# A change to a kernel

A Trainium2 kernel in raw Bass. Each change is traced through the code before it is run; then its result is given, and at the end why.

## The inputs

From the reference program:

~~~python
D_MODEL = 2048
BATCH = 1
SEQ = 256
DEPTH = 1
DEC_BATCH = 8
DEC_SEQ = 1
PAST_LEN = 2048
PAGE_SIZE = 128
HEAD_DIM = 128
H_DN = 8
H_MOBA = 8
W_DN = H_DN * HEAD_DIM
W_MOBA = H_MOBA * HEAD_DIM
W_MIX = W_DN + W_MOBA
CONV_W = 4
CONV_CH = 3 * W_DN
DN_CHUNK = 64
MOBA_BLOCK = 256
MOBA_TOPK = 3
MOBA_Q_CHUNK = 16
N_BUCKETS = 32
MAX_DISTANCE = 128
N_MEM = 256
H_X = 4
W_X = H_X * HEAD_DIM
D_FF = -(-(8 * D_MODEL) // (3 * 256)) * 256
ALPHA = (2 * DEPTH) ** 0.25
BETA_INIT = (8 * DEPTH) ** -0.25
LN_EPS = 1e-5
RMS_EPS = 1e-6
L2_EPS = 1e-6
OFF_ZA = 3 * W_DN
OFF_BA = 4 * W_DN
OFF_AA = OFF_BA + H_DN
OFF_QB = OFF_AA + H_DN
OFF_KB = OFF_QB + W_MOBA
OFF_VB = OFF_KB + W_MOBA
W_IN_COLS = OFF_VB + W_MOBA
kernel_name = 'hybrid_gdn_moba_decoder_step'
~~~

The reference program's inputs, by name, type and shape:

~~~text
x_prompt: float32 [1, 256, 2048]
x_sample: float32 [8, 1, 2048]
cache_k: float32 [1, 160, 128, 8, 128]
cache_v: float32 [1, 160, 128, 8, 128]
cache_mem_k: float32 [1, 8, 256, 4, 128]
cache_mem_v: float32 [1, 8, 256, 4, 128]
state_dn: float32 [1, 8, 8, 128, 128]
state_conv: float32 [1, 8, 3, 3072]
page_table: int32 [8, 16]
mem_prompt: float32 [1, 256, 2048]
w_in: float32 [1, 2048, 7184]
dn_conv_w: float32 [1, 4, 3072]
dn_a_log: float32 [1, 8]
dn_dt_bias: float32 [1, 8]
dn_norm_w: float32 [1, 128]
w_out: float32 [1, 2048, 2048]
rel_bias: float32 [32, 8]
x_wq: float32 [1, 2048, 512]
x_wkv: float32 [1, 2048, 1024]
x_wo: float32 [1, 512, 2048]
ffn_w1: float32 [1, 2048, 11264]
ffn_w2: float32 [1, 5632, 2048]
ln_g: float32 [1, 3, 2048]
ln_b: float32 [1, 3, 2048]
~~~

## The kernel

This version passes the check below. Parts that the changes do not touch are left out, as marked.

~~~python
from contextlib import ExitStack
import math
import numpy as np
import concourse.bass as bass
from concourse import mybir
F32 = mybir.dt.float32
F32R = mybir.dt.float32r
I32 = mybir.dt.int32
U32 = mybir.dt.uint32
ACT = mybir.ActivationFunctionType
ALU = mybir.AluOpType
AXX = mybir.AxisListType.X
# ... lines 13 to 19 left out
H = 8
# ... lines 21 to 35 left out
CONV_ROWS = NSAMP * (CONV_W - 1) * 24
# ... lines 37 to 91 left out
def wait(eng, steps, name, i=0):
    eng.wait_ge(steps.sem, steps.at(name, i))
def build(nc, a, o):
    ctx = ExitStack()
    with ctx:
# ... lines 97 to 100 left out
        def steps(name, names, start=0):
            return Steps(sem(name), names, start)
# ... lines 103 to 160 left out
        sc = small(CONV_ROWS)
        sc_v = sc.rearrange("p (b j c) -> p j c b", b=NSAMP, j=3)
# ... lines 163 to 236 left out
        acc2 = sb("acc2", [P, T])
        sX = ExitStack()
        xq = sb("xq", [P, HX, T], stack=sX)
        xk = sb("xk", [P, NSAMP, HX, N_MEM], stack=sX)
        mem_h = sb("mem_h", [P, KC, N_MEM], F32R, sX)
        with ExitStack() as staged:
            mem_in = sb("mem_in", [P, KC, N_MEM], stack=staged)
        mem_l = sb("mem_l", [P, KC, N_MEM], F32R, sX)
        mem_k = sb("mem_k", [P, HX, N_MEM], stack=sX)
        mem_v = sb("mem_v", [P, 2, HX * P], stack=sX)
        xqz = sb("xqz", [P, NSAMP * HX * 32], stack=sX)[:]
        sX.close()
        spare = C[:, _C["levels"][0]:]
        at = 0
        def room(width, rows_=P):
            nonlocal at
            at += width
            return spare[0:rows_, at - width:at]
        xpz = room(2 * NSAMP * HX * 8).rearrange("p (t b h c) -> p t b h c", t=2, b=NSAMP, h=HX)
        xp_stat = room(6 * HX).rearrange("p (s n) -> p s n", s=3)
        xs_stat = room(3)
        xprob = acc2[:, 0:N_MEM]
        xo_rows = room(4 * P, 8)
        def xv(b):
            return xk[:, b].rearrange("p h n -> p (h n)").rearrange("p (t h n) -> p t h n", t=2, h=HX)
        assert at <= C_COLS - _C["levels"][0]
        xt_flat = xt[:].rearrange("p k n -> p (k n)")
        xatt_p, xatt_pt = xt_flat[:, 0:2048], xt_flat[:, 2048:4096]
        sF = ExitStack()
        gh = sb("gh", [P, KC, T], F32R, sF)
        gl = sb("gl", [P, KC, T], F32R, sF)
        sg = sb("sg", [P, T], stack=sF)
        gu = sb("gu", [P, 2, T], stack=sF)
        state = sb("state", [P, 2, H, P], stack=sF)
        ub = sb("ub", [P, 2, H, P], stack=sF)
        rx = sb("rx", [P, 2, 5, T + 8], F32R, sF)
        wgb = sb("wgb", [P, 8, 2], stack=sF)
        tw = sb("tw", [P, 2, T], stack=sF)
        fsum = sb("fsum", [P, 4, T], stack=sF)
        sF.close()
        psum_g = ctx.enter_context(nc.psum_tensor("psum_g", [P, 2, 512], F32))
        M = ctx.enter_context(nc.psum_tensor("M", [P, 6, 512], F32))
        d_const, d_tabs, d_small, d_ab = (sem(n) for n in ("d_const", "d_tabs", "d_small", "d_ab"))
        d_x = [sem(f"d_x{g}") for g in range(PARTS)]
        d_w, d_v, d_y = ([sem(f"{n}{g}") for g in range(PARTS - 1)] for n in ("d_w", "d_v", "d_y"))
        d_eye = sem("d_eye")
        d_mem, mem_out = sem("d_mem"), sem("mem_out")
        raw_full = [sem(f"raw_full{s}") for s in range(2)]
        hi_done, raw_used, mm_done, psum_free = (sem(n) for n in ("hi_done", "raw_used", "mm_done", "psum_free"))
        gr_done = sem("gr_done")
        conv_kept = sem("conv_kept")
        s_out = sem("s_out")
        s_pe = steps("s_pe", ["ab", "abt", "cum", "gr"])
        s_act = steps("s_act", [f"{n}{g}" for g in range(PARTS) for n in ("hx", "hw", "hv")] + ["h2", "abt", "beta", "exp", "ln1", "ea", "ngc", "eg", "dtot", "kdec",
            "sdec", "sbeta", "beta2", "ghc", "ptab", "gr", "brow"])
        s_dve = steps("s_dve", [f"{n}{g}" for g in range(PARTS) for n in ("lx", "lw", "lv")] + ["l2", "sel1", "sel2", "sel", "ab", "y", "mn", "sp", "g", "gsp", "bsp", "tot", "bdec",
            "cv0", "cv1", "cv1a", "cv2", "cv2a"])
        s_pool = steps("s_pool", ["ab0", "neg", "relr"])
        q_pool, q_dve = (steps(f"q_{e}", [name]) for e, name in (("pool", "clear"), ("dve", "spread")))
        a_pe = steps("a_pe", ["norm"])
        a_act = steps("a_act", ["silu_qk", "silu_s", "silu_v", "square", "log", "rsq"])
        a_dve = steps("a_dve", [f"t{k}{s}" for s in range(3) for k in range(4)] + ["smp"])
        a_nrm = steps("a_nrm", ["q", "k"])
        a_pool = steps("a_pool", ["edge"])
        n_act, n_pe, n_dve = (steps(f"n_{e}", names) for e, names in (("act", ["sq", "log", "rsq"]), ("pe", ["sum"]),
                                                                    ("dve", ["q", "k"])))
        se_act = steps("se_act", ["rows0"])
        se_dve = steps("se_dve", ["rows1", "gate", "best", "best_i", "best_f", "picked", "pick", "page_f", "wide"])
        d_ptab = sem("d_ptab")
        lv = range(LEVELS)
        b_pe = steps("b_pe", ["gcb", "kk", "kt", "qk", "vt"] + [f"{n}{l}" for l in lv[1:-1] for n in ("t1_", "xt_")] +
                     [f"{n}{LEVELS - 1}" for n in ("t1_", "yt_", "xt_")] + ["kc", "u0", "s1", "u1", "s2", "o", "rms"])
        b_act = steps("b_act", ["egb", "dec", "kcn", "u0", "s1", "u1", "sq", "oc", "log", "rsq"])
        b_dve = steps("b_dve", ["da", "qd", "at0", "rk", "kd", "qkd", "vb", "ct", "t1_0", "x_0", "y_1"] +
                      [n for l in lv[1:-2] for n in (f"t1_{l}", f"x_{l}", f"y_{l + 1}")] +
                      [f"t1_{LEVELS - 2}", f"x_{LEVELS - 2}", f"t1_{LEVELS - 1}", f"y_{LEVELS - 1}", "y_end", "sdec", "sf", "ow"])
        b_mask = steps("b_mask", ["tg"] + [f"cm{l}" for l in lv])
        e_pe = steps("e_pe", ["index", "own", "pt"])
        e_act = steps("e_act", ["exp", "pt"])
        e_dve = steps("e_dve", ["prod", "last", "c0", "index"] + [f"c{n}" for n in range(1, BLOCKS)] +
# ... lines 317 to 323 stand in the diff
        slope_in = [sem(f"slope_in{s}") for s in range(2)]
        v_full = [sem(f"v_full{s}") for s in range(3)]
        v_used, v_weights = sem("v_used"), sem("v_weights")
        d_state = [sem(f"d_state{s}") for s in range(2)]
        g_pe = steps("g_pe", ["kq", "rows0", "rows1", "turn"])
        g_act = steps("g_act", ["r0", "r1"])
        g_dve = steps("g_dve", ["kqp", "clear", "a", "k", "zk", "qk", "gq", "zq", "v0", "v1", "keep", "r0", "r1", "so"])
        w_pe = steps("w_pe", ["fold"])
        w_act = steps("w_act", ["rows"])
        w_dve = steps("w_dve", ["out"])
        u_out = sem("u_out")
        h_in, h_ub = ([sem(f"{n}{s}") for s in range(2)] for n in ("h_in", "h_ub"))
        h_out = [sem(f"h_out{s}") for s in range(2)]
        h_dve = steps("h_dve", ["g", "k", "s"])
        f_pe = steps("f_pe", ["rms", "read2", "read3"])
        f_act = steps("f_act", ["sq", "log", "rsq", "hi2", "hi3", "hi0", "hi1"])
        f_dve = steps("f_dve", ["ow", "lo2", "oz", "lo3", "lo0", "lo1"])
        k_full = [sem(f"k_full{s}") for s in range(K_RING)]
        k_used = sem("k_used")
        d_resid = sem("d_resid")
        sum_done, sq_made, sq_added = (sem(n) for n in ("sum_done", "sq_made", "sq_added"))
        SUMS, SQUARES = (0, 16, 16, 32), (0, 16, 16, 32)
        q4 = range(4)
        LN_PARTS = [slice(0, 2), slice(2, 4), slice(4, 8), slice(8, 12), slice(12, 14), slice(14, 16)]
        NG = len(LN_PARTS)
        ROUND = (0, None, 1)
        l_pe = steps("l_pe", ["sum", "var"])
        l_act = steps("l_act", ["log", "rstd"] + [f"{n}{g}" for g in range(NG) for n in "ah"])
        l_dve = steps("l_dve", ["mean", "msq", "var", "vmax", "c0", "c1", "n0", "n1", "c2", "n2", "c3", "n3", "c4", "n4", "c5", "n5"])
        l_lo = steps("l_lo", [f"lo{g}" for g in range(NG)])
        xk_full, xv_full = sem("xk_full"), [sem(f"xv_full{g}") for g in range(2)]
        m_act, m_dve = (steps(f"m_{e}", [f"{n}{g}" for g in range(PARTS)]) for e, n in (("act", "h"), ("dve", "l")))
        x_pool = steps("x_pool", ["zero"])
        x_pe = steps("x_pe", ["sc", "ss", "pt", "st", "v0", "out", "v1", "so", "half", "sum", "sq"])
        x_act = steps("x_act", ["exp", "sexp", "pt", "mv", "oh", "row0", "row1", "soh"])
        x_dve = steps("x_dve", ["qz", "mx", "smx", "rc", "src", "spn", "pn", "xpz", "mv", "ol", "row2", "row3", "sol"])
        r_act = steps("r_act", ["gb", "h0", "q0", "h1", "q1", "h2", "q2", "h3", "h4", "q3", "log", "rstd"])
        r_dve = steps("r_dve", ["gb", "l0", "l1", "half", "l2", "l3", "l4", "s1", "s2", "s3", "s4", "sum", "p1", "p2", "p3", "p4", "sq",
                                "mean", "msq", "var", "vmax"])
        gh_done, gl_done = sem("gh_done"), sem("gl_done")
        wg_done, fx_done, sg_done, gu_done = (sem(n) for n in ("wg_done", "fx_done", "sg_done", "gu_done"))
        ctr_done, scl_done, aff_done, up_done, low_done = (sem(n) for n in ("ctr_done", "scl_done", "aff_done", "up_done", "low_done"))
        y_ready, y_out = sem("y_ready"), sem("y_out")
        STAGES = {}
        at_unit = 0
        for name, n in (("q", 8), ("a", 32), ("b", 16), ("out", 16), ("wk", 4), ("xq", 4), ("wv", 4), ("xo", 4),
                        ("w1a", 32), ("w2a", 16), ("w1b", 32), ("w2b", 16), ("w1c", 24), ("w2c", 16)):
            STAGES[name] = (at_unit // 4, n // 4)
            at_unit += n
        UNITS = 4 * (STAGES["a"][1] + STAGES["b"][1])
        KEY_UNITS = 4 * STAGES["a"][1]
        PAIR_FIRST, PAIR_SPAN = 11, 8
        A_, B_, C_, D_ = 2, 3, 4, 5
        def pair_at(u):
            p, r = divmod(u - PAIR_FIRST, PAIR_SPAN)
            return (p, r) if 0 <= p < 4 else (-1, -1)
        def bank4(b):
            return M[:, b].rearrange("p (w n) -> p w n", n=P)
        def halves(b, second=0):
            return M[:, b, second * 256:second * 256 + 256].rearrange("p (h n) -> p h n", h=2)
        def flat4(x):
            return x.rearrange("p w n -> p (w n)")
        BURST_UNITS = sorted([u for u in range(KEY_UNITS) if u not in (5, 9)] + [18, 26])
        def bursts_at(u):
            return [j for j in range(KEY_UNITS) if BURST_UNITS[j] == u]
        def groups_at(u, end):
            group = 2 * (u - KEY_UNITS - 3) + end - 1
            return (group,) if 0 <= group < 16 else ()
        FIRST_HEAD = KEY_UNITS + 3
        FIRST_Z = KEY_UNITS + 8
        block = ctx.enter_context(nc.Block())
        def load_unit(sp, turn, u, src, nk=KC):
            sp.wait_ge(raw_used, turn * 4 + (u + 1))
            sp.dma_start(raw[:, u % 2, 0:nk], src).then_inc(raw_full[u % 2], 16)
        def upper(act, turn, u, nk=KC):
            act.wait_ge(raw_full[u % 2], turn * 32 + 16 * (u // 2 + 1))
            act.wait_ge(mm_done, turn * 4 + (u + 1))
            nc.scalar.copy(wh[:, u % 2, 0:nk], raw[:, u % 2, 0:nk]).then_inc(hi_done, 1)
        def lower(eng, turn, u, nk=KC):
            eng.wait_ge(hi_done, turn * 4 + (u + 1))
# ... lines 404 to 410 left out
        def products(pe, out, s, w_at, x_hi, x_lo, nk, before=lambda k: None, after=lambda k: None, done=None, order=(),
                     read=None, read_at=()):
# ... lines 413 to 488 left out
        def _(sp):
# ... lines 490 to 508 left out
            sp.dma_start(sc, a["state_conv_t"]).then_inc(d_tabs, 16)
# ... lines 510 to 704 left out
        def _(act):
# ... lines 706 to 844 left out
            def value_rows(j):
                wait(act, c_pe, "tv", j)
# ... lines 847 to 852 left out
            def turned(j):
                wait(act, c_pe, "tp", j)
# ... lines 855 to 1117 left out
        def _(dve):
# ... lines 1119 to 1380 left out
            def scores_max(j):
                wait(dve, c_pe, "sc", j)
# ... lines 1383 to 1396 left out
            def head_out(j):
                wait(dve, c_pe, "oo", j)
# ... lines 1399 to 1624 left out
            wait(dve, x_pe, "sc")
# ... lines 1626 to 1843 left out
        def _(pe):
# ... lines 1845 to 1960 left out
                elif s == 19:
                    wait(pe, b_dve, "y_end", p)
                    each(lambda h: col(A_, h), lambda h: rk[:, h], lambda h: yi[:, 2 * h + 1], range(2))
                    each(lambda h: col(A_, h, 256), lambda h: yi[:, 2 * h], lambda h: vb[:, 2 * h], range(2))
                elif s == 21:
                    wait(pe, b_act, "u0", p)
                    each(lambda h: col(B_, h), lambda h: kd[:, 2 * h], lambda h: uu[:, 2 * h], range(2))
                elif s == 23:
                    wait(pe, b_act, "s1", p)
                    for h in range(2):
                        nc.tensor.matmul(col(C_, h), yi[:, 2 * h + 1], vb[:, 2 * h + 1], start=True, stop=False)
                        last = nc.tensor.matmul(col(C_, h), kcn[:, h], s1[:, h], start=False, stop=True)
                    last.then_inc(b_pe.sem, 1)
                elif s == 25:
                    wait(pe, b_act, "u1", p)
                    each(lambda h: col(B_, h, 256), lambda h: kd[:, 2 * h + 1], lambda h: uu[:, 2 * h + 1], range(2))
                    for h in range(2):
                        nc.tensor.matmul(col(A_, 2 * h), uu[:, 2 * h], qkd[:, 2 * h], start=True, stop=True)
                        nc.tensor.matmul(col(A_, 2 * h + 1), uu[:, 2 * h + 1], qkd[:, 2 * h + 1], start=True, stop=False)
                        last = nc.tensor.matmul(col(A_, 2 * h + 1), s1[:, h], qd[:, h], start=False, stop=True)
                    last.then_inc(b_pe.sem, 1)
                elif s == 27:
                    wait(pe, b_act, "sq", p)
                    nc.tensor.matmul(M[:, C_], ones, flat4(at0), start=True, stop=True).then_inc(b_pe.sem, 1)
            def value_turn(j):
                pe.wait_ge(psum_free, 4 * turn + KEY_UNITS + j + 3)
                if j == 0:
                    wait(pe, a_act, "log", 7)
                else:
                    wait(pe, c_dve, "oo", j - 1)
                for t in range(2):
                    last = nc.tensor.transpose(M[:, D_, t * P:(t + 1) * P], kv[:, H + j, t * P:(t + 1) * P], ident)
                last.then_inc(c_pe.sem, 1)
            def head_scores(j):
                if j == 0:
                    wait(pe, n_act, "log")
                for t in range(2):
                    out = M[:, 1, P * t:P * t + P * (t + 1)]
                    last = nc.tensor.matmul(out, qb[:, j, t * P:(t + 1) * P], kv[:, j, 0:P * (t + 1)], start=True, stop=True)
                last.then_inc(c_pe.sem, 1)
            def head_turn(j):
                wait(pe, c_dve, "pr", j)
                for w in range(3):
                    last = nc.tensor.transpose(M[:, 1, w * P:(w + 1) * P], att_p[:, w * P:(w + 1) * P], ident)
                last.then_inc(c_pe.sem, 1)
            def head_values(j):
                wait(pe, c_act, "tp", j)
                nc.tensor.matmul(M[:, D_, 256:256 + P], vk_rows[:, 0], att_pt[:, 0], start=True, stop=True)
                nc.tensor.matmul(M[:, D_, 256 + P:512], vk_rows[:, 0], att_pt[:, 1], start=True, stop=False)
                nc.tensor.matmul(M[:, D_, 256 + P:512], vk_rows[:, 1], att_pt[:, 2], start=False, stop=True).then_inc(c_pe.sem, 1)
            def page_values(group):
                if group == 0:
                    pe.wait_ge(v_weights, 1)
                    wait(pe, e_act, "pt")
                elif group % 2 == 0:
                    wait(pe, w_act, "rows", group // 2 - 1)
                pe.wait_ge(v_full[group % 3], 48 * (group // 3 + 1))
                for d in range(TOPK):
                    for e_ in range(8):
                        rows = 32 * (e_ % 4)
                        last = nc.tensor.matmul(M[rows:rows + 4, 0, (group % 2) * P:(group % 2 + 1) * P],
                                                weights[d][:, group, e_], v_pages[3 * (group % 3) + d][:, e_ * P:(e_ + 1) * P],
                                                start=(d == 0 and e_ < 4), stop=(d == TOPK - 1 and e_ >= 4),
                                                skip_group_check=True)
                last.then_inc(v_used, 1)
            def state_rows(s):
                pe.wait_ge(d_state[s], 16 * 8)
                if s == 0:
                    wait(pe, g_dve, "keep")
                for h in range(H):
                    for g in range(4):
                        b = 4 * s + g
                        nc.tensor.matmul(M[32 * g:32 * g + 16, 2 + s, 0:P], zk[:, b, h], state_half(b, h // 4)[:, h % 4],
                                         start=(h == 0), stop=False, skip_group_check=True)
                for g in range(4):
                    last = nc.tensor.matmul(M[32 * g:32 * g + 16, 2 + s, 0:P], vz[:, 4 * s + g], ident, start=False, stop=True,
                                            skip_group_check=True)
                last.then_inc(g_pe.sem, 1)
            def beside(u, k):
                j = u - FIRST_HEAD
# ... lines 2041 to 2049 stand in the diff
                        wait(pe, se_act, "rows0")
                        wait(pe, se_dve, "wide")
                        for d in range(TOPK):
                            for g in range(4):
                                last = nc.tensor.matmul(M[32 * g:32 * g + 32, 0, 16 * d:16 * d + 16], wide[:, 32 * d:32 * d + 32],
                                                        ident[0:64, g:64:4], start=True, stop=True)
                        last.then_inc(e_pe.sem, 1)
                    elif u == KEY_UNITS + 2:
                        wait(pe, n_act, "sq")
                        nc.tensor.matmul(M[:, 1, 0:P], ones, smp_rs.rearrange("p c b -> p (c b)"), start=True,
                                         stop=True).then_inc(n_pe.sem, 1)
                elif k == 5:
                    if u == KEY_UNITS + 1:
                        wait(pe, e_dve, "index")
                        nc.tensor.matmul(M[0:64, 0, 448:449], prod.rearrange("p b h -> p (b h)"), ones[:, 0:1], start=True,
                                         stop=True).then_inc(e_pe.sem, 1)
                    elif 0 <= u - KEY_UNITS - 5 < NSAMP:
                        b = u - KEY_UNITS - 5
                        wait(pe, w_act, "rows", b)
                        if b == 0:
                            wait(pe, e_dve, "diag")
                            nc.tensor.matmul(M[:, 0, 320:384], const("ones", 64), own_diag, start=True, stop=True)
                        for s in range(2):
                            at_b = 256 + 8 * b + 4 * s
                            last = nc.tensor.matmul(M[:, 0, at_b:at_b + 4], v_rows[:, s], const("fold"), start=True, stop=True)
                        last.then_inc(w_pe.sem, 1)
                elif k == 7:
                    for group in groups_at(u, 0):
                        page_values(group)
                elif k == 9:
                    if u == KEY_UNITS + 3:
                        wait(pe, e_dve, "norm")
                        for e_ in range(8):
# ... lines 2083 to 2090 stand in the diff
                        nc.tensor.matmul(M[:, 4, 0:64], ones, dsm[:, 0].rearrange("p b h -> p (b h)"), start=True,
                                         stop=True).then_inc(g_pe.sem, 1)
                    elif u == UNITS - 3:
                        wait(pe, g_act, "r1")
                        wait(pe, g_dve, "r1")
                        for s in range(2):
                            last = nc.tensor.transpose(M[:, 4, s * P:(s + 1) * P], u_rows[:, s], ident)
                        last.then_inc(g_pe.sem, 1)
# ... lines 2099 to 2104 stand in the diff
                        nc.tensor.matmul(M[:, 4, 256:320], ones, f_tmp[:, 0].rearrange("p h b -> p (h b)"), start=True,
                                         stop=True).then_inc(f_pe.sem, 1)
            def behind(u):
                for j in bursts_at(u):
                    score(j // 4, j % 4)
                if u in (UNITS - 5, UNITS - 4):
                    state_rows(u - (UNITS - 5))
                for group in groups_at(u, 1):
                    page_values(group)
            mixed = tuple(range(8, KC)) + tuple(range(8))
            for u in range(UNITS):
                i = u // 4 - 1
                if 0 <= i < n and u % 4 == 2:
                    norms(i)
                if u == UNITS - 1:
                    unit(pe, turn, u, XH, XL, after=lambda k: beside(u, k), order=mixed, read=f_pe.sem, read_at=(11, 15))
                else:
                    unit(pe, turn, u, XH, XL, after=lambda k: beside(u, k))
                behind(u)
            def gathered(i, sums, squares):
                pe.wait_ge(sum_done, SUMS[i + 1])
                for j, x in enumerate(sums):
                    nc.tensor.matmul(M[:, 0, 0:T], ones, x, start=(j == 0), stop=False)
                pe.wait_ge(sq_added, SUMS[i + 1])
                for j, x in enumerate(squares):
                    nc.tensor.matmul(M[:, 1, 0:T], ones, x, start=(j == 0), stop=False)
            def last_sum(i, turn, units, x_last):
                pe.wait_ge(psum_free, 4 * turn + units + 2)
                for x in x_last:
                    last = nc.tensor.matmul(M[:, 0, 0:T], ones, x, start=False, stop=(x is x_last[-1]))
                last.then_inc(l_pe.sem, 1)
            def last_square(i, sq_last):
                pe.wait_ge(sq_made, SQUARES[i + 1])
                for x in sq_last:
                    last = nc.tensor.matmul(M[:, 1, 0:T], ones, x, start=False, stop=(x is sq_last[-1]))
                last.then_inc(l_pe.sem, 1)
            def normed(i):
                return lambda k: [wait(pe, l_lo, f"lo{g}", i) for g in range(NG) if LN_PARTS[g].start == k]
            turn, n = STAGES["out"]
            for u in range(4):
                unit(pe, turn, u, XH, XL, order=mixed,
                     before=lambda k: wait(pe, f_dve, f"lo{k // 4}") if u == 0 and k % 4 == 0 else None)
            with pe.Fori(1, n) as i:
                for u in range(4):
                    unit(pe, i + turn, u, XH, XL)
            gathered(0, [acc[:]], [acc2[:]])
            turn_out, (turn, n) = turn, STAGES["wk"]
            wait(pe, m_dve, f"l{PARTS - 1}")
            MH, ML = (lambda k: mem_h[:, k]), (lambda k: mem_l[:, k])
            def statistics(k):
                if k == 3:
                    last_sum(0, turn_out, 16, [xf[:, 15]])
                elif k == 7:
                    last_square(0, [xt[:, 1]])
            for u in range(4):
                unit(pe, turn, u, MH, ML, width=N_MEM, after=statistics if u == 0 else lambda k: None)
            turn, n = STAGES["xq"]
            for u in range(4):
                unit(pe, turn, u, XH, XL, before=normed(0) if u == 0 else lambda k: None)
            pe.wait_ge(psum_free, 4 * (turn + n) + 2)
            for h in range(HX):
                for t in range(2):
                    last = nc.tensor.matmul(M[:, h, t * 256:(t + 1) * 256], xq[:, h, t * P:(t + 1) * P], mem_k[:, h],
                                            start=True, stop=True)
            last.then_inc(x_pe.sem, 1)
            wait(pe, x_dve, "qz")
            pe.wait_ge(xk_full, 16 * NSAMP)
            for bh in range(2):
                for h in range(HX):
                    for g in range(4):
                        b = 4 * bh + g
                        at = (b * HX + h) * 32
                        last = nc.tensor.matmul(M[32 * g:32 * g + 32, 4, 0:N_MEM], xqz[:, at:at + 32], xk[:, b, h],
                                                start=(bh == 0 and h == 0), stop=(bh == 1 and h == HX - 1),
                                                skip_group_check=True)
            last.then_inc(x_pe.sem, 1)
            turn, n = STAGES["wv"]
            def memory_values(u):
                pe.wait_ge(raw_used, turn * 4 + (u + 3))
                w_at = lambda w, k: w[:, u % 2].rearrange("p (k c) n -> p k (c n)", c=4)[:, k]
# ... lines 2185 to 2343 left out
~~~

## The check

Each version is built for the chip and then run in the instruction-level simulator with its race detector on. The run must end, and the outputs must be finite and agree with the reference within bounds. A version can fail by a data race, a semaphore race, a deadlock, NaN or inf, wrong values, a read of memory that it has not written, or a refusal by the build. The simulator fills memory that was never written with NaN and refuses most reads of bytes that still belong to an earlier tile.

## Change 1, to the kernel above

~~~diff
--- before.py
+++ after.py
@@ -317,7 +317,7 @@
                       ["own", "max", "rsum", "norm", "diag", "pv"])
         e_pool = steps("e_pool", ["zp", "zk"])
         e_out = sem("e_out")
-        c_pe = steps("c_pe", ["tv", "sc", "tp", "oo"])
+        c_pe = steps("c_pe", ["sc", "tv", "tp", "oo"])
         c_act = steps("c_act", ["tv", "e", "tp"])
         c_dve = steps("c_dve", ["big", "mx", "rc", "pr", "oo"])
         z_act, z_dve = (steps(f"z_{e}", [name]) for e, name in (("act", "z"), ("dve", "oz")))
@@ -2041,9 +2041,9 @@
                 p, r = pair_at(u)
                 if k % 4 == 3 and 0 <= r < 7:
                     delta(p, 4 * r + k // 4)
-                if k == 3 and 0 <= j - 1 < H:
+                if k == 4 and 0 <= j - 1 < H:
                     head_turn(j - 1)
-                elif k == 6 and 0 <= j - 1 < H:
+                elif k == 8 and 0 <= j - 1 < H:
                     head_values(j - 1)
                 if k == 1:
                     if u == KEY_UNITS + 1:
@@ -2083,8 +2083,6 @@
                             last = nc.tensor.matmul(M[0:96, 0, 64 * e_:64 * e_ + 64], probs[:, e_:256 * TOPK:8], ident[0:64, 0:64],
                                                     start=True, stop=True)
                         last.then_inc(e_pe.sem, 1)
-                    if 0 <= j < H:
-                        value_turn(j)
                     if u == KEY_UNITS + 10:
                         wait(pe, g_dve, "kqp")
                         wait(pe, b_act, "rsq", 3)
@@ -2099,6 +2097,9 @@
                 elif k == 13:
                     if 0 <= j < H:
                         head_scores(j)
+                elif k == 14:
+                    if 0 <= j < H:
+                        value_turn(j)
                 elif k == 10:
                     if u == UNITS - 1:
                         wait(pe, f_act, "sq")
~~~

### Trace

1. Hunks in order.
- `c_pe` becomes `["sc", "tv", "tp", "oo"]`, which changes only the thresholds of two names.
- `head_turn(j - 1)` moves from k == 3 to k == 4 (bank 1), and `head_values(j - 1)` from k == 6 to k == 8 (bank D_ = 5, columns 256:512).
- `value_turn(j)` leaves k == 9.
- It reappears in a new `elif k == 14` branch, after `head_scores(j)` at k == 13 (bank 5, columns 0:256).

2. Constants. `STAGES["a"]` has 32 units, so KEY_UNITS = 32 and UNITS = 48. FIRST_HEAD = 35, so heads 0 to 7 start in units 35 to 42. KC = 2048/128 = 16, so k runs 0 to 15 and k == 14 exists. The new branch sits in the second if-chain; no printed earlier branch takes 14. The k == 4 and k == 8 tests are in their own chain, which hides nothing.

3. Does the semaphore count still name the right instruction? Steps are counted per head in list order. New issue order for head 0: sc at unit 35 k 13 (count 1), tv at k 14 (2), tp at unit 36 k 4 (3), oo at k 8 (4). Head 1 then gives sc 5 and tv 6 in unit 36. Head 7 ends with sc 29 and tv 30 in unit 42, and tp 31 and oo 32 in unit 43. `0 <= j - 1 < H` admits j = 8, so the tail is issued. List and issue order agree, and the consumers call `wait(act, c_pe, "tv", j)` and the like by name. The Trainium skill states that matmuls complete in program order, so the counts rise in that order.

4. Does head_scores(j) lose a wait it inherited? Formerly `wait(pe, c_dve, "oo", j - 1)` ran before it. It writes bank 1, columns 0:384. The earlier contents are the transposes of head_turn(j-1), read by ACT; `head_values(j-1)` at k 8 waits `c_act "tp"`, before k 13. The earlier scores were consumed before `c_dve "pr"`, awaited by head_turn. For j = 0, bank 1 held the n_pe sum, and `wait(pe, n_act, "log")` is still there. Keys and queries precede unit 32. Bank 1 is covered.

5. Is bank 5 safe for value_turn(j) at k 14? It still waits `c_dve "oo"`, j - 1, so the values of head j-1 have been read. Columns 0:256 were read by ACT in value_rows(j-1); `c_act` lists tv before tp, and head_values(j-1) waited tp. For j = 0 the `a_act "log"`, 7 wait travels with the function. The Trainium skill warns that different engines may not touch one bank and quadrant together; these waits separate the printed users of bank 5.

6. Does vk_rows survive? ACT rewrites it after tv j; PE read it in oo j-1, six positions earlier in the same unit. tv j completes after oo j-1, so ACT cannot overtake. att_pt is rewritten after tp j, also later than oo j-1.

7. Can head_scores before value_turn close a wait cycle? ACT's value_rows(j) holds ACT until k 14. `c_act` puts tv before e, so exp(j) starts after both sc and tv, and head_turn(j) stands in the next unit. Of the `c_pe` steps, DVE's `scores_max` needs sc only. No cycle arises within the head pipeline.

8. Which other PE waits now lie ahead of value_turn? At unit 42, k 9: `wait(pe, g_dve, "kqp")` and `wait(pe, b_act, "rsq", 3)`, formerly behind value_turn(7). If ACT placed rsq of pair 3 after value_rows(7), a cycle would exist. The rms matmul of pair 3 is step 27: p = 3 starts at unit 35, so r = 6, unit 41, k 15. Its input is ready before unit 42, well ahead of k 9. The ACT order is left out; the printed lines show no cycle.

9. The other waits crossed: `n_act "log"` for j = 0, whose sum was issued in unit 34; and delta at k 11, step 4r+2, while the printed delta steps 19, 21, 23, 25 and 27 are all odd. Moving head_values past k 7 crosses delta steps 21 (u0) and 25 (u1), both awaiting ACT; neither shows a need for oo. `groups_at(u, 0)` at k 7 yields odd groups, so only `v_full` is awaited. Remaining ACT and DVE placement is in left-out lines.

10. Weighing: counts, bank reuse and row buffers close. The riskiest access is the write of bank 5 at k 14, closed by `wait(pe, c_dve, "oo", j - 1)`. A hang through the unit 42 wait on rsq is the main possible fault, unproved by any printed line. The forecast is a pass.

Verdict before the run: it passes the check (chance of passing: 66 in 100).

### Result

The version passed the check. It also gave the right result on a Trainium2 chip.

## Why change 1 passed

A near version failed with a data race:

~~~text
PsumBankConflict: PSUM bank conflict (core 0): Activation READ(M) and the earlier PE WRITE(M) both use PSUM bank 7, partitions 0-31, and nothing orders them: the earlier instruction is PE instruction #3465 and engine Activation is only synchronized with PE instructions through #3460.
Prior Instruction I-10784 :  PE Matmult out=[dt.float32@M_set+2688:[[3072, 128], [1, 128]]] in=[dt.float32@C_set:[[2078, 128], [1, 128]], dt.float32@kv_set+2240:[[4224, 128], [1, 128]]] start_tensor_calc=True stop_tensor_calc=True is_transpose=True tile_size=(128, 128) tile_position=(0, 0)  update:S[c_pe]++1
[cut]
~~~

From that version to this one:

~~~diff
--- before.py
+++ after.py
@@ -318,5 +318,5 @@
         e_pool = steps("e_pool", ["zp", "zk"])
         e_out = sem("e_out")
-        c_pe = steps("c_pe", ["tv", "sc", "tp", "oo"])
+        c_pe = steps("c_pe", ["sc", "tv", "tp", "oo"])
         c_act = steps("c_act", ["tv", "e", "tp"])
         c_dve = steps("c_dve", ["big", "mx", "rc", "pr", "oo"])
~~~

The easiest place to break was the pairing of issue order with the count in `c_pe`. In this version `head_scores(j)` runs at k == 13 and `value_turn(j)` at k == 14, so the scores' increment arrives first for each head. A wait by name is only a threshold, 4j plus the name's position in the list. `c_pe = steps("c_pe", ["sc", "tv", "tp", "oo"])` makes "sc" 4j + 1 and "tv" 4j + 2, which matches the order of issue. The body of `Steps.at` is left out; the printed lists and waits by name imply this rule.

The near version differs only in that list, with "tv" first. ACT's `wait(act, c_pe, "tv", j)` then asks for 4j + 1, which the scores already supply. ACT may read bank 5 of `M` while the transposes are still writing it. The message agrees: PE instruction #3465 is a transpose at `M_set+2688`, and 2688 = 5·512 + 128, the second half of `value_turn`'s output. It carries `S[c_pe]++1`, while ACT is synchronized only through #3460. `psum_g` takes two banks, so M's bank 5 is likely PSUM bank 7. That ACT's read is in `value_rows` is likely, as its body is left out.

The Trainium skill's PSUM page makes two engines in one bank and quadrant at once an error.

The trace in hindsight. The forecast was right. Step 3 decided it: it recounted the order of issue against the new list and found sc 1, tv 2, tp 3, oo 4 for head 0, and 29 to 32 for head 7. Those counts hold.

Steps 4 to 6 rested partly on left-out bodies of ACT and DVE, and steps 8 and 9 on their unprinted instruction order. The passing run settles for the simulator the doubt of step 8, a hang at `wait(pe, b_act, "rsq", 3)` ahead of `value_turn(7)`. The separate chip run gave the right result, so no hang occurred there either.

To carry over. When two instructions that increment one counting semaphore swap places in the issue order, check that the list of step names that sets the wait thresholds is swapped with them, or a wait can be met by the wrong increment.
